# A change to a kernel

A Trainium2 kernel in raw Bass. Each change is traced through the code before it is run; then its result is given, and at the end why.

## The inputs

From the reference program:

~~~python
D_MODEL = 1024
BATCH = 1
SEQ = 1024
DEPTH = 2
DEC_BATCH = 8
DEC_SEQ = 16
PAST_LEN = 256
CHUNK = 64
QBLOCK = 128
N_GROUPS = 4
GROUP_W = D_MODEL // N_GROUPS
MIX_W = N_GROUPS * GROUP_W
EPS = 1e-6
MLA_H = 4
MLA_DN = 64
MLA_DR = 32
MLA_DV = GROUP_W // MLA_H
MLA_R = 128
ROPE_THETA = 10000.0
DIFF_H = 4
DIFF_DH = GROUP_W // (2 * DIFF_H)
SGU_H = 4
SGU_CHUNK = 128
SGU_DC = GROUP_W // SGU_H
GDN_H = 4
GDN_DK = GROUP_W // GDN_H
GDN_DV = GROUP_W // GDN_H
GDN_CONV = 4
GDN_CHUNK = 64
D_FF = 2816
FFN_CONV = 3
T5_BUCKETS = 32
T5_MAX_DIST = 128
IN_COLS = (MLA_H * (MLA_DN + MLA_DR), MLA_R, MLA_DR,
           2 * DIFF_H * DIFF_DH, 2 * DIFF_H * DIFF_DH, 2 * DIFF_H * DIFF_DH,
           GROUP_W, GROUP_W,
           3 * GROUP_W, GROUP_W, GDN_H, GDN_H)
D_IN = sum(IN_COLS)
kernel_name = 'hybrid_streaming_encoder_step'
~~~

The reference program's inputs, by name, type and shape:

~~~text
x_prompt: float32 [1, 1024, 1024]
x_sample: float32 [8, 16, 1024]
cache_mla_latent: float32 [2, 8, 256, 128]
cache_mla_krope: float32 [2, 8, 256, 32]
cache_diff_k: float32 [2, 8, 256, 4, 2, 32]
cache_diff_v: float32 [2, 8, 256, 4, 64]
state_gdn_conv: float32 [2, 8, 3, 768]
state_gdn_s: float32 [2, 8, 4, 64, 64]
state_ffn_conv: float32 [2, 8, 2, 5632]
t5_table: float32 [32, 4]
final_g: float32 [1024]
norm1_g: float32 [2, 1024]
w_in: float32 [2, 1024, 2856]
mla_lat_g: float32 [2, 128]
mla_w_uk: float32 [2, 128, 4, 64]
mla_w_uv: float32 [2, 128, 4, 64]
diff_lam_q1: float32 [2, 32]
diff_lam_k1: float32 [2, 32]
diff_lam_q2: float32 [2, 32]
diff_lam_k2: float32 [2, 32]
diff_sub_g: float32 [2, 64]
sgu_ln_g: float32 [2, 256]
sgu_ln_b: float32 [2, 256]
sgu_w: float32 [2, 4, 128, 128]
sgu_b: float32 [2, 4, 128]
gdn_conv_w: float32 [2, 4, 768]
gdn_a_log: float32 [2, 4]
gdn_dt_bias: float32 [2, 4]
gdn_norm_g: float32 [2, 64]
w_out: float32 [2, 1024, 1024]
norm2_g: float32 [2, 1024]
ffn_w_up: float32 [2, 1024, 5632]
ffn_conv_w: float32 [2, 3, 5632]
ffn_w_down: float32 [2, 2816, 1024]
~~~

## The kernel

This version passes the check below. Parts that the changes do not touch are left out, as marked.

~~~python
from contextlib import ExitStack, contextmanager
import concourse.bass as bass
from concourse import mybir
F32 = mybir.dt.float32
F32R = mybir.dt.float32r
ALU = mybir.AluOpType
ACT = mybir.ActivationFunctionType
AX_X = mybir.AxisListType.X
P = 128
DEPTH = 2
D_MODEL, SEQ, DEC_BATCH, DEC_SEQ, PAST = 1024, 1024, 8, 16, 256
SAMPLE = DEC_BATCH * DEC_SEQ
TOK = SEQ + SAMPLE
KD = D_MODEL // P
TT = TOK // P
PT_TILES = SEQ // P
NB, BLK = 3, TOK // 3
HEADS, HD = 4, 64
MLA_DN, MLA_DR, MLA_R = 64, 32, 128
D_FF = 2816
# ... lines 21 to 26 stand in the diff
MLA_TILES, DIFF_TILES, SGU_TILES, GDN_TILES = 6, 4, 2, 8
MLA_AT, DIFF_AT, SGU_AT, GDN_AT = 0, 6, 10, 12
IN_TILES = 20
PC = {}
_n = 0
for _name, _w in (("norm1_g", KD), ("norm2_g", KD), ("lat_g", 1), ("sub_g", 1), ("gdn_g", 1), ("lam_init", 1),
                  ("one_minus_lam", 1), ("a_log", HEADS), ("dt_bias", HEADS), ("lam_q1", 32), ("lam_k1", 32),
# ... lines 34 to 39 left out
for _name, _w in (("ident", P), ("head_put", 32), ("flip", P), ("flip16", P), ("upto", P),
# ... lines 41 to 47 left out
for _name, _w in (("sel8", DEC_BATCH * 64), ("other8", P), ("first_half", P), ("second_half", P), ("head_get", 4 * P)):
# ... lines 49 to 51 left out
class Link:
    def __init__(self, eng, sem):
        self.eng, self.sem, self.n = eng, sem, 0
    def __call__(self, ins):
        self.n += 1
        ins.then_inc(self.sem, 1)
# ... lines 58 to 64 left out
def ffn_tiles():
    parts = FF_TILES // 2
    tiles, ups = [], 0
# ... lines 68 to 77 left out
def build(nc, d):
    top = ExitStack()
    with top:
        slab = 212736 // 4
        top.enter_context(nc.sbuf_tensor("slab", [P, slab], F32))
        base = nc.sbuf_base - 4 * slab
        used = {}
        def at(name, shape, byte, dtype=F32):
            used[name] = used.get(name, 0) + 1
            size = 4
            for n in shape[1:]:
                size *= n
            byte = int(byte)
            assert byte % 32 == 0 and byte + size <= 4 * slab, (name, byte, size)
            return nc.alloc_sbuf_tensor_at(name if used[name] == 1 else f"{name}_{used[name]}", shape, dtype,
                                           offset=base + byte)
        def R(rows, more=0):
            return 49152 + int(rows * ROW) // 32 * 32 + more
# ... lines 96 to 120 left out
        o_diff = at("o_diff", [P, 2, TOK], R(16))
        gate_b = at("gdn_gate_back", [P, 2, TOK], R(18))
# ... lines 123 to 131 left out
        o_sgu = at("o_sgu", [P, 2, TOK], R(10))
        ss = at("square_sums", [P, NB, BLK], 8576)
        x_keep = nc.dram_tensor("x_keep", (P, KD, TOK), F32, kind="Internal").ap()
        sgu_keep = nc.dram_tensor("sgu_keep", (P, 2, TOK), F32, kind="Internal").ap()
# ... lines 136 to 141 left out
        s_col = at("s_col", [P, PT_TILES, HEADS], R(35, 2176))
        PS = top.enter_context(nc.psum_tensor("PS", [P, 8, 512], F32))
        keep_names = ("w_in0", "w_in1", "w_hi", "w_lo", "x_moved", "kept_out", "out_done", "y_moved")
        lsem = [top.enter_context(nc.semaphore(n)) for n in keep_names]
        w_loaded, (w_hid, w_lod, x_moved, kept_out, out_done, y_moved) = lsem[0:2], lsem[2:]
        def C(name):
            return cst[:, CC[name][0]:CC[name][1]]
        def G(name, a=0, b=None):
            lo, hi = PC[name]
            return par[:, lo + a:(hi if b is None else lo + b)]
        def K8(name, rows, a=0, b=None):
            lo, hi = C8[name]
            rows = rows if isinstance(rows, slice) else slice(0, rows)
            return cst8[rows, lo + a:(hi if b is None else lo + b)]
# ... lines 156 to 165 left out
        def stage(*names):
            with ExitStack() as st:
                sems = [st.enter_context(nc.semaphore(n)) for n in names]
# ... lines 169 to 192 left out
        def w_load(sp, l, n):
# ... lines 194 to 197 left out
            src, w = w_source(l, n)
# ... lines 199 to 245 left out
        def bank(n, b, r=P):
# ... lines 247 to 252 left out
                def _(act):
                    for b in range(NB):
                        if b >= 2:
                            act.wait_ge(sum_ready, b - 1)
                        act.activation(sq[:, b % 2], x[:, :, b * BLK:(b + 1) * BLK], ACT.Square).then_inc(sq_ready, 1)
                    for b in range(NB):
                        act.wait_ge(recip_done, b + 1)
                        act.sqrt(PS[:, b, 0:BLK], PS[:, b, 0:BLK]).then_inc(root_done, 1)
                @block.tensor
                def _(pe):
                    for b in range(NB):
                        pe.wait_ge(sq_ready, b + 1)
                        for k in range(KD):
                            mm = pe.matmul(PS[:, b, 0:BLK], ones[:, :], sq[:, b % 2, k, :],
                                           start=(k == 0), stop=(k == KD - 1))
                        mm.then_inc(sum_ready, 1)
# ... lines 269 to 301 left out
                    def _(sp):
                        sp.dma_start(par[:, :], d["par"][l]).then_inc(pin, 16)
                        for n in range(WSLOTS):
                            w_load(sp, l, n)
                        sp.dma_start(cst[:, :], d["consts"]).then_inc(pin, 16)
                        sp.dma_start(cst8[:, :], d["consts8"]).then_inc(pin, 16)
                        sp.dma_start(x_keep, x[:, :, :]).then_inc(x_moved, 16)
                        for n in range(WSLOTS, 2 * WSLOTS):
                            w_load(sp, l, n)
                        sp.wait_ge(pin, 48)
                        sp.wait_ge(x_moved, 16)
# ... lines 313 to 330 left out
                def _(pe):
                    for b in range(NB):
                        pe.wait_ge(sqr, b + 1)
                        for k in range(KD):
                            mm = pe.matmul(PS[:, b, 0:BLK], ones[:, :], sq[:, b % 2, k, :],
                                           start=(k == 0), stop=(k == KD - 1))
                        mm.then_inc(smr, 1)
# ... lines 338 to 364 left out
                def _(pool):
                    for u in range(0, len(units), 2):
                        rest(pool, u).then_inc(hl, 1)
                    if first:
                        w_low(pool, 0)
                        w_low(pool, 1)
# ... lines 371 to 383 left out
                def _(sp):
                    sp.dma_start(wsT[:, :, :, :], d["sgu_wT"][l]).then_inc(spar, 16)
                    sp.dma_start(ln[:, :, :], d["sgu_ln"][l]).then_inc(spar, 16)
                    sp.dma_start(sb[:, :, :, :], d["sgu_b"][l]).then_inc(spar, 16)
                    for n in range(SV_AT + 4, MLA_W + 4):
                        w_load(sp, l, n)
                    sp.wait_ge(vnr, TT)
                    sp.dma_start(d["o_sv"][l], sv[:, TT - 1, :]).then_inc(so, 16)
                    sp.wait_ge(so, 16)
# ... lines 393 to 409 left out
                def _(pool):
                    for n in range(SU_AT, MLA_W + 2):
                        w_low(pool, n)
# ... lines 413 to 531 left out
                def _(pool):
                    for n in range(MLA_W + 2, OUT_W + 2):
                        w_low(pool, n)
# ... lines 535 to 615 left out
        def diff_stage(l, bias_p, bias_s):
            own = lambda n: "A"
            halves = at("split_rows", [P, 2, 2, TOK], R(24), F32R)
            with stage("prod_ready", "freed_a", "dv_ready", "dv_freed", "lam_link", "lam_exp", "lam_dot", "bias_in",
# ... lines 620 to 643 left out
                def _(pe):
                    products(pe, DQK_W, DIFF_TILES, ready, {"A": fa}, own)
                    token_products(pe, DV_AT, 256, dvr, dvf)
                @block.gpsimd
                def _(pool):
                    for n in range(DQK_W + 2, GDN_W + 1):
                        w_low(pool, n)
                    stack_copies(pool, 0, kq_in, stacked)
                    w_low(pool, GDN_W + 1)
                @block.scalar
                def _(act):
                    w_high(act, DQK_W + 2)
                    act.wait_ge(ldot, 1)
                    act.activation(lam[:, 42:44], lam[:, 40:42], ACT.Exp).then_inc(lexp, 1)
                    for n in range(DIFF_TILES):
                        for b in range(NB):
                            act.wait_ge(ready, n * NB + b + 1)
                            dst = (dkT if n < 2 else dqT)[:, n % 2, b * BLK:(b + 1) * BLK]
                            act.mul(dst, bank(n, b), 1.0 if n < 2 else 32 ** -0.5).then_inc(fa, 1)
                        w_high(act, DQK_W + 3 + n)
                    act.wait_ge(dvr, TT)
                    w_high(act, GDN_W + 1)
                @block.vector
                def _(dve):
# ... lines 668 to 677 left out
                    for n in range(DIFF_TILES):
                        src = (dkT if n < 2 else dqT)[:, n % 2, :]
                        if n >= 2:
                            dve.wait_ge(kept[n % 2], 256)
                        for b in range(NB):
                            cols = slice(b * BLK, (b + 1) * BLK)
                            dve.wait_ge(fa, n * NB + b + 1)
                            dve.tensor_copy(halves[:, n % 2, 0, cols], src[:, cols]).then_inc(high, 1)
                            dve.wait_ge(high, n * NB + b + 1)
                            ins = dve.tensor_tensor(halves[:, n % 2, 1, cols], src[:, cols],
                                                    halves[:, n % 2, 0, cols].bitcast(F32), ALU.subtract)
                        ins.then_inc(split, 1)
# ... lines 690 to 692 left out
        def expand_stage(kT, val, lat_s):
            with stage("wide_ready", "wide_freed", "turned") as (block, (wready, wfreed, tready)):
                @block.tensor
                def _(pe):
                    for pr in range(2):
                        for c in range(2):
                            pe.matmul(PS[:, 2 * pr + c, :], wuk[:, pr * P:(pr + 1) * P],
                                      latT[:, 512 * c:512 * c + 512], start=True, stop=True).then_inc(wready, 1)
                    for t in range(PT_TILES):
                        if t >= 4 and t % 2 == 0:
                            pe.wait_ge(wfreed, t // 2 - 1)
                        pe.matmul(PS[:, 4 + (t // 2) % 2, 256 * (t % 2):256 * (t % 2) + 256],
                                  latT[:, t * P:(t + 1) * P], wuv[:, :], start=True, stop=True).then_inc(wready, 1)
                    pe.transpose(PS[:, 6, 0:P], latT[:, SM], C("ident")).then_inc(tready, 1)
                @block.scalar
                def _(act):
                    for pr in range(2):
                        for c in range(2):
                            act.wait_ge(wready, 2 * pr + c + 1)
                            for e in range(2):
                                act.copy(kT[0:64, 2 * pr + e, 512 * c:512 * c + 512],
                                         PS[64 * e:64 * e + 64, 2 * pr + c, :])
                @block.vector
                def _(dve):
                    for t in range(0, PT_TILES, 2):
                        dve.wait_ge(wready, 4 + t + 2)
                        dve.tensor_copy(val[:, t:t + 2, :], PS[:, 4 + (t // 2) % 2, :].rearrange(
                            "p (a c) -> p a c", a=2)).then_inc(wfreed, 1)
                    dve.wait_ge(tready, 1)
                    dve.tensor_copy(lat_s[:, :], PS[:, 6, 0:P])
                @block.gpsimd
                def _(pool):
                    for hh in range(HEADS):
                        pool.tensor_copy(kT[64:96, hh, :], krT[64:96, 0:SEQ])
                    for half in range(2):
                        cols = slice(64 * half, 64 * half + 64)
                        pool.memset(qT[96:97, :, 0:SEQ].rearrange("p h (i c) -> p h i c", c=P)[:, :, :, cols],
                                    1.0 - half)
                        pool.memset(kT[96:97, :, :].rearrange("p h (i c) -> p h i c", c=P)[:, :, :, cols],
                                    NEG * half)
        ATT_SEMS = ("s_ready", "max_done", "p_done", "r_ready", "p_scaled", "w_ready", "pt_ready", "pt_done", "av_done",
                    "o_done", "att_link")
        def prompt_attention(block, sems, comps, q_of, k_of, v_of, Pb, PTb, stat, bias, o_out, minus_lam=None):
            s_ready, max_done, p_done, r_ready, p_scaled, w_ready, pt_ready, pt_done, av_done, o_done, lnk = sems
            units = [(i, hh) for i in range(PT_TILES) for hh in range(HEADS)]
            U = len(units)
# ... lines 739 to 783 left out
            def _(dve):
                link = Link(dve, lnk)
                def maxima(v):
                    i, hh = units[v]
                    n = P * (i + 1)
                    for c in range(comps):
                        dve.wait_ge(s_ready, comps * v + c + 1)
                        if bias is not None:
                            w = min(n, 256)
                            near = S(v, c)[:, n - w:n]
                            link(dve.tensor_tensor(near, near, bias(hh)[:, 256 - w:256], ALU.add))
                        dve.tensor_reduce(stat[:, 0, v, c:c + 1], S(v, c)[:, 0:n], AX_X, ALU.max,
                                          negate=True).then_inc(max_done, 1)
                maxima(0)
                for v in range(U):
# ... lines 799 to 808 left out
                    if comps == 2:
                        dve.wait_ge(p_scaled, v + 1)
                        dve.scalar_tensor_tensor(out=Pb[:, v % 2, 0, 0:n], in0=Pb[:, v % 2, 1, 0:n],
                                                 scalar=stat[:, 2, v, 1:2], in1=Pb[:, v % 2, 0, 0:n],
                                                 op0=ALU.mult, op1=ALU.add).then_inc(w_ready, 1)
# ... lines 814 to 818 left out
            def _(act):
                def copy_turned(v):
# ... lines 821 to 824 left out
                    act.copy(PTb[:, v % 2, 0:P * (i + 1)], PTP[:, 0:P * (i + 1)]).then_inc(pt_done, 1)
                def copy_out(i):
                    act.wait_ge(av_done, HEADS * (i + 1))
                    act.copy(o_out[:, :, i * P:(i + 1) * P],
                             PS[:, 6 + i % 2, 0:256].rearrange("p (t q) -> p t q", t=2)).then_inc(o_done, 1)
                for v in range(U):
# ... lines 831 to 838 left out
                    if comps == 2:
                        act.wait_ge(r_ready, v + 1)
                        act.mul(Pb[:, v % 2, 0, 0:n], Pb[:, v % 2, 0, 0:n], stat[:, 2, v, 0:1]).then_inc(p_scaled, 1)
                    if v >= 1:
                        copy_turned(v - 1)
                    if hh == 2 and i >= 1:
# ... lines 845 to 948 stand in the diff
            pad = taps - 1
            return pad + SEQ + DEC_BATCH * (pad + DEC_SEQ), pad + SEQ
        def sample_view(row, taps, off, n):
            w, s0 = conv_rows(taps)
            return row[:, s0:w].rearrange("p (b j) -> p b j", b=DEC_BATCH)[:, :, off:off + n]
        def diff_gdn_stage(l, bias):
            pad = GDN_TAPS - 1
            W, S0 = conv_rows(GDN_TAPS)
            L = W - pad
            Pb = at("diff_P", [P, 2, 2, SEQ], R(24))
            PTb = at("diff_PT", [P, SEQ], R(24, 16384))
            stat = at("diff_stat", [P, 3, PT_TILES * HEADS, 2], R(24, 20480))
# ... lines 961 to 965 left out
            att = [(pair, i, e) for pair in range(2) for i in range(PT_TILES) for e in range(2)]
            U = len(att)
            HALF = U // 2
# ... lines 969 to 975 left out
            def turns(i):
                return [slice(t, min(t + 4, i + 1)) for t in range(0, i + 1, 4)]
# ... lines 978 to 991 left out
            with stage(*names) as (block, sems):
# ... lines 993 to 995 left out
                def _(sp):
# ... lines 997 to 1009 left out
                    def projection():
                        for t in range(ITEMS):
# ... lines 1012 to 1015 left out
                            if j == 0 and 0 <= n < 6:
                                sp.wait_ge(cdone, n + 1)
                                sp.dma_start(y_keep[:, n, 0:SEQ], acc[:, 0:SEQ]).then_inc(acc_kept, 16)
# ... lines 1019 to 1021 left out
                            if j == 0 and 6 <= n < GDN_TILES:
                                sp.wait_ge(fa, (n + 1) * NB)
                                sp.dma_start(gate_keep[:, n - 6, :], row[:, n % 2, 0:TOK]).then_inc(row_kept, 16)
# ... lines 1025 to 1082 left out
                def _(pe):
                    def attention():
# ... lines 1085 to 1098 left out
                        def turn(v, j):
                            ts = turns(att[v][1])[j]
# ... lines 1101 to 1151 left out
                def _(dve):
                    def attention():
                        link = Link(dve, dlnk)
                        def maxima(v):
                            pair, i, e = att[v]
                            n = P * (i + 1)
                            w = min(n, 256)
                            for c in range(2):
                                dve.wait_ge(s_ready, 2 * v + c + 1)
                                near = S(c)[:, n - w:n]
                                link(dve.tensor_tensor(near, near, bias[:, 2 * pair + e, 256 - w:256], ALU.add))
                                dve.tensor_reduce(stat[:, 0, v, c:c + 1], S(c)[:, 0:n], AX_X, ALU.max,
                                                  negate=True).then_inc(max_done, 1)
                        maxima(0)
                        yield True
                        for v in range(U):
                            pair, i, e = att[v]
                            n = P * (i + 1)
                            dve.wait_ge(p_done, 2 * (v + 1))
# ... lines 1171 to 1182 stand in the diff
                        dve.tensor_copy(s_col[:, :, :].rearrange("p i (t e) -> p t i e", e=2),
                                        stat[:, 1, :, 0].rearrange("p (t i e) -> p t i e", t=2, e=2))
                        yield True
                    def projection():
                        link = Link(dve, glnk)
                        for t in range(ITEMS):
                            n, j = divmod(t - 26, TILE_ITEMS)
                            if 0 <= n < 6 and j % 2 == 0 and j // 2 < GDN_TAPS:
                                j //= 2
                                r = row[:, n % 2, :]
                                w = G("gdn_conv", n * GDN_TAPS + j, n * GDN_TAPS + j + 1)
# ... lines 1194 to 1199 left out
                                else:
                                    ins = dve.scalar_tensor_tensor(out=acc[:, 0:L], in0=r[:, j:j + L], scalar=w,
                                                                   in1=acc[:, 0:L], op0=ALU.mult, op1=ALU.add)
                                    if j < GDN_TAPS - 1:
                                        link(ins)
                                    else:
                                        ins.then_inc(cdone, 1)
# ... lines 1207 to 1209 left out
                def _(act):
                    def attention():
                        def copy_turned(v, j):
                            ts = turns(att[v][1])[j]
# ... lines 1214 to 1216 left out
                            act.copy(PTb[:, ts.start * P:ts.stop * P],
                                     PS[:, 4, 0:(ts.stop - ts.start) * P]).then_inc(pt_done, 1)
                        def copy_out(m):
                            pair, i = divmod(m, PT_TILES)
                            act.wait_ge(av_done, 2 * (m + 1))
                            act.copy(d_out[:, pair, i * P:(i + 1) * P], PS[:, 5, 0:P]).then_inc(o_done, 1)
# ... lines 1223 to 1241 left out
                    def projection():
                        for t in range(ITEMS):
# ... lines 1244 to 1247 left out
                            if j == 0 and 0 <= u < GDN_TILES * NB:
                                n, b = divmod(u, NB)
                                src = PS[:, 6 + u % 2, 0:BLK]
# ... lines 1251 to 1255 left out
                                if n >= 6:
                                    act.copy(r[:, b * BLK:(b + 1) * BLK], src).then_inc(fa, 1)
                                elif b < 2:
                                    act.copy(r[:, pad + b * BLK:pad + (b + 1) * BLK], src).then_inc(fa, 1)
# ... lines 1260 to 1267 left out
        def gdn_mix_stage(l):
            order = [0, 2, 1, 3]
            LAG = 3
# ... lines 1271 to 1273 left out
            LT = at("decay_gap", [P, HEADS, P], R(22, 2624))
# ... lines 1275 to 1297 left out
            with stage(*names) as (block, sems):
                (s0_in, zeroed, v_zero, g_wide_ready, decay_ready, decay_done, dec_ready, ec_ready, er_done, gap_arg, gap_exp,
                 gap_masked, kv_ready, kb_ready, qd_ready, kbT_ready, kbT_done, gk_ready, nt0_done, qk_done, n0_ready,
                 n0_done, nt_ready, nt_done, n_ready, n_done, inc_ready, sol_done, wT_ready, wT_done, ws_ready,
                 ws_copied, ws_turned, vn_done, st_ready, st_done, o_ready, o_done, ktm_ready, s_out, lnk) = sems
                def levels(t):
                    return 6 if t < PT_TILES else 4
                L = levels(0)
# ... lines 1306 to 1324 left out
                def _(sp):
                    sp.dma_start(x[:, :, :], x_keep).then_inc(x_moved, 16)
                    sp.dma_start(gate_b[:, :, :], gate_keep).then_inc(y_moved, 16)
                    sp.wait_ge(zeroed, 1)
                    for r in range(2):
                        rows = slice(64 * r, 64 * r + 64)
                        sp.dma_start(Sb[rows, :, :, 64 * r:64 * r + 64], d["c_gs"][l, rows]).then_inc(s0_in, 16)
                    sp.wait_ge(st_done, 2 * PT_TILES)
                    for r in range(2):
                        rows = slice(64 * r, 64 * r + 64)
                        sp.dma_start(d["o_gs_p"][l, rows], S[rows, 0, :, 64 * r:64 * r + 64]).then_inc(s_out, 16)
                    sp.wait_ge(st_done, 2 * PT_TILES + 1)
                    for r in range(2):
                        rows = slice(64 * r, 64 * r + 64)
                        sp.dma_start(d["o_gs_s"][l, rows], Sb[rows, :, :, 64 * r:64 * r + 64]).then_inc(s_out, 16)
                    sp.wait_ge(s_out, 64)
                    sp.wait_ge(x_moved, 32)
                    sp.wait_ge(y_moved, 32)
                @block.gpsimd
                def _(pool):
# ... lines 1345 to 1355 left out
                    for b in range(DEC_BATCH):
                        ins = pool.tensor_scalar(ktm[:, b, :], kt[:, PT_TILES % LAG, :], C("batch_of_row")[:, b:b + 1],
# ... lines 1358 to 1360 left out
                def _(pe):
# ... lines 1362 to 1368 left out
                    def prep(t, i):
# ... lines 1370 to 1390 left out
                        elif i == 3:
                            pe.wait_ge(kbT_done, t + 1)
                            for r in range(2):
                                rows = slice(64 * r, 64 * r + 64)
# ... lines 1395 to 1659 left out
                def _(sp):
                    for n in range(OUT_W + 4, FFN_W + 4):
                        w_load(sp, l, n)
# ... lines 1663 to 1714 left out
                def _(pool):
                    for b in range(NB):
                        low(pool, 0, b).then_inc(olp, 1)
                    for n in range(KD):
                        w_low(pool, OUT_W + n + 2)
                        if n >= 2:
                            for b in range(NB):
                                i = NB * (n - 2) + b
                                pool.wait_ge(sqr, i + 1)
                                pool.wait_ge(sqa, i)
                                pool.tensor_tensor(ss[:, b, :], ss[:, b, :], sq[i % 2][:, :], ALU.add).then_inc(sqa, 1)
# ... lines 1726 to 1740 left out
        def ffn_stages(l):
            pad = FFN_TAPS - 1
            W, _ = conv_rows(FFN_TAPS)
            L = W - pad
# ... lines 1745 to 1753 left out
            with stage("aux_in", "up_ready", "up_freed", "down_ready", "added",
# ... lines 1755 to 1760 left out
                def _(sp):
                    sp.dma_start(old[:, :, :], d["c_fconv"][l]).then_inc(aux, 16)
                    for n in range(FFN_W + 4, W_TILES):
                        w_load(sp, l, n)
                    sp.wait_ge(kept, ups)
                    sp.dma_start(d["o_fconv"][l], new[:, :, :]).then_inc(sout, 16)
                    sp.wait_ge(sout, 16)
# ... lines 1768 to 1867 left out
                def _(dve):
# ... lines 1869 to 1902 left out
                    def convolve(c, t):
# ... lines 1904 to 1911 left out
                        for tap in range(1, FFN_TAPS):
                            for a, b in ((0, L // 2), (L // 2, L)):
                                ins = dve.scalar_tensor_tensor(out=acc[:, a:b], in0=row[:, tap + a:tap + b], scalar=w(tap),
# ... lines 1915 to 1937 left out
                    def add(u):
# ... lines 1939 to 1961 left out
        def samples_stage(l, lat_s):
# ... lines 1963 to 1973 left out
            with stage("mla_q_ready", "mla_q_out", "mla_s_ready", "mla_max_done", "mla_p_done", "mla_pn_done",
# ... lines 1975 to 1988 left out
                def _(sp):
                    sp.dma_start(y[:, :, :], y_keep).then_inc(y_moved, 16)
                    sp.wait_ge(y_moved, 16)
# ... lines 1992 to 2080 left out
                def _(act):
                    def latent():
                        yield True
                        yield True
                        for u in range(4):
# ... lines 2086 to 2094 left out
                            act.copy(mPT[:, u % 2, 0:PAST], PS[:, 3, 0:PAST])
                            act.copy(mPT[0:DEC_SEQ, u % 2, PAST:384], PS[0:DEC_SEQ, 3, PAST:384]).then_inc(ptd, 1)
                            yield True
                            yield True
                        yield True
                    def diff():
                        yield True
                        for b in range(DEC_BATCH):
                            act.wait_ge(dmx, b + 1)
                            if b >= 2:
# ... lines 2105 to 2110 stand in the diff
                                act.wait_ge(dav, b - 1)
                            act.copy(WT[:, b % 2, 0:2, :].rearrange("p a c -> p (a c)"), PS[:, 2, 0:128])
                            act.copy(WT[0:DEC_SEQ, b % 2, 2, :], PS[0:DEC_SEQ, 2, 128:192]).then_inc(wd, 1)
                            yield True
# ... lines 2115 to 2120 stand in the diff
                        link = Link(dve, mlnk)
                        def maximum(u):
                            dve.wait_ge(msr, u + 1)
                            dve.tensor_reduce(mstat[:, 0, u:u + 1], PS[:, 5 + u % 2, 0:KEYS], AX_X, ALU.max,
                                              negate=True).then_inc(mmx, 1)
                        dve.tensor_copy(qrs[64:96].rearrange("p b h q -> p h b q"),
                                        qT[64:96, :, SM].rearrange("p h (b q) -> p h b q", b=DEC_BATCH))
# ... lines 2128 to 2147 left out
                        dve.tensor_copy(o_mla[:, :, SM], PS[:, 5, 0:256].rearrange("p (t q) -> p t q", t=2))
                        yield True
                    def diff():
# ... lines 2151 to 2156 left out
                        for t in range(2):
                            for hc in range(4):
                                ins = dve.tensor_scalar(
# ... lines 2160 to 2162 left out
                        ins.then_inc(qd, 1)
# ... lines 2164 to 2179 left out
                        for e in range(2):
                            rows = slice(64 * e, 64 * e + 64)
# ... lines 2182 to 2191 left out
                def _(sp):
                    sp.dma_start(fg[:, :], d["final_g"]).then_inc(fin, 16)
                    sp.wait_ge(fin, 16)
# ... lines 2195 to 2197 left out
                def _(sp):
                    sp.dma_start(d["o_y"], yT[:, :, :]).then_inc(yo, 16)
                    sp.wait_ge(yo, 16)
        with stage("const_in", "hot_ready", "t5_out", "t5_stored", "t5_read", "flip_ready", "setup_link") as (
                block, (const_in, hot_ready, t5_out, t5_stored, t5_read, flip_ready, lnk)):
            if True:
# ... lines 2204 to 2210 left out
                def _(sp):
# ... lines 2212 to 2218 left out
                    for h in range(HEADS):
                        src = bass.AP(d["t5_far"].tensor, h * 512 + 129, [[1, P], [1, 256]])
                        sp.dma_start(fl[:, h * 256:(h + 1) * 256], src).then_inc(t5_read, 16)
                    for h in range(HEADS):
                        for c in range(2):
                            r = 32 * h + 16 * c
                            src = bass.AP(d["t5_far"].tensor, h * 512 + 113, [[1, 16], [1, 256]])
                            sp.dma_start(fl[r:r + 16, 1024:1280], src).then_inc(t5_read, 16)
                            src = bass.AP(d["t5_far"].tensor, h * 512 + 369, [[1, 16], [1, 16]])
                            sp.dma_start(fl[r:r + 16, 1280:1296], src).then_inc(t5_read, 16)
                    sp.wait_ge(lnk, 2)
# ... lines 2230 to 2233 left out
                def _(pe):
                    pe.wait_ge(const_in, 64)
                    pe.matmul(PS[0:HEADS, 0, :], t5[:, :], hot[:, :], start=True, stop=True).then_inc(hot_ready, 1)
                    pe.wait_ge(t5_read, 16 * 20)
                    for c in range(2):
                        pe.matmul(PS[:, 1 + c, :], C("flip"), fl[:, 512 * c:512 * c + 512], start=True, stop=True)
                    pe.matmul(PS[:, 3, 0:272], C("flip16"), fl[:, 1024:1296], start=True, stop=True).then_inc(flip_ready, 1)
                @block.vector
                def _(dve):
# ... lines 2243 to 2250 left out
                    dve.tensor_copy(bias_p[:, :, :], PS[:, 1:3, :].rearrange("p a (h c) -> p (a h) c", c=256)).then_inc(lnk, 1)
# ... lines 2252 to 2254 left out
                    dve.wait_ge(lnk, 1)
                    dve.tensor_scalar(bias_p[0:64, :, 192:256], bias_p[0:64, :, 192:256], NEG, None, ALU.add).then_inc(lnk, 1)
        with nc.Fori(0, DEPTH) as l:
# ... lines 2258 to 2269 left out
            PTb = at("mla_PT", [P, 2, SEQ], R(19.8))
            stat = at("mla_stat", [P, 3, PT_TILES * HEADS, 1], R(21.6))
            with stage(*ATT_SEMS, "caches", "tail_done") as (block, (*sems, caches, tail_done)):
                @block.sync
                def _(sp):
                    sp.dma_start(o_diff[:, :, :], d_out[:, :, :]).then_inc(kept_out, 16)
# ... lines 2276 to 2279 left out
                    for t in range(2):
                        sp.dma_start(cache_dk[:, :, t, PAST:KEYS],
                                     d["o_dk"][l][:, t, SM].rearrange("p (b j) -> p b j", b=DEC_BATCH)).then_inc(caches, 16)
# ... lines 2283 to 2285 left out
                    sp.wait_ge(kept_out, 32)
                    sp.dma_start(own_v[:, :, :], d["o_dv"][l][:, TT - 1, :].rearrange("(b j) c -> j b c", b=DEC_BATCH)
# ... lines 2288 to 2291 left out
                def _(pool):
                    pool.tensor_copy(cache_lT[:, :, PAST:KEYS], latT[:, SM].rearrange("p (b j) -> p b j", b=DEC_BATCH)
                                     ).then_inc(tail_done, 1)
                    pool.wait_ge(tail_done, 1)
                    pool.wait_ge(kept_out, 32)
                    pool.tensor_copy(cache_kr[64:96, :, PAST:KEYS],
                                     krT[64:96, SM].rearrange("p (b j) -> p b j", b=DEC_BATCH))
                prompt_attention(block, sems, 1, lambda hh, i, r: qT[0:r, hh, i * P:(i + 1) * P],
# ... lines 2300 to 2311 stand in the diff
        y_stage()
def layouts(a):
    import numpy as np
    c = np.ascontiguousarray
    o = {}
    o["xT"] = c(np.concatenate([a["x_prompt"].reshape(SEQ, D_MODEL), a["x_sample"].reshape(SAMPLE, D_MODEL)])
                .T.reshape(KD, P, TOK).transpose(1, 0, 2))
    def tiled(w):
        L, K, N = w.shape
# ... lines 2321 to 2327 left out
    cols = [q[..., 0:64].reshape(DEPTH, D_MODEL, 256), q[..., 64:96].reshape(DEPTH, D_MODEL, P),
            swapped(q[..., 64:96]).reshape(DEPTH, D_MODEL, P), w[:, :, 384:512], kr, swapped(kr), zero,
            w[:, :, 544:800], w[:, :, 800:1056], w[:, :, 1312:1568], w[:, :, 1824:2592], w[:, :, 2592:2848]]
# ... lines 2331 to 2366 left out
    put("sub_g", np.tile(a["diff_sub_g"], (1, 2))[:, :, None])
    put("gdn_g", np.tile(a["gdn_norm_g"], (1, 2))[:, :, None])
# ... lines 2369 to 2384 left out
    row, col = i[:, None], i[None, :]
# ... lines 2386 to 2419 left out
    inv = (np.float32(10000.0) ** (-np.arange(0, 32, 2, dtype=np.float32) / np.float32(32))).astype(np.float32)
# ... lines 2421 to 2428 left out
def program(nc, arrays):
# ... lines 2430 to 2434 left out
    d["t5_far"] = nc.dram_tensor("t5_by_distance", (HEADS, 512), F32, kind="Internal").ap()
# ... lines 2436 to 2467 left out
~~~

## The check

Each version is built for the chip and then run in the instruction-level simulator with its race detector on. The run must end, and the outputs must be finite and agree with the reference within bounds. A version can fail by a data race, a semaphore race, a deadlock, NaN or inf, wrong values, a read of memory that it has not written, or a refusal by the build. The simulator fills memory that was never written with NaN and refuses most reads of bytes that still belong to an earlier tile.

## Change 1, to the kernel above

~~~diff
--- before.py
+++ after.py
@@ -21,6 +21,7 @@
 FF_TILES = D_FF // P
 GDN_TAPS, FFN_TAPS = 4, 3
 EPS = 1e-6
+SUB_EPS = 1e-5
 RING = 3
 NEG = -1e30
 SM = slice(SEQ, TOK)
@@ -845,104 +846,107 @@
                         copy_out(i - 1)
                 copy_turned(U - 1)
                 copy_out(PT_TILES - 1)
-        def head_norm_stage(src, tiles, div, eps, scale_of, base=8, gate=None, prepare=None, silu=False, sums_of=None):
-            SLOTS, BACK = 4, 5
+        def head_norm_stage(parts, div, eps, prepare=None, sums_of=None, late=(), load=None):
+            tiles, BACK = len(parts), 5
             rows = 2 * tiles
-            sq = at("head_sq", [P, SLOTS, BLK], R(base))
-            inv = at("head_inv", [8, NB, BLK], R(base + 2))
-            eps_s = at("eps_s", [HEADS, TOK], R(base + 3))
+            SLOTS, PER = 2 * tiles, NB
+            sq = at("head_sq", [P, SLOTS, BLK], R(24))
+            inv = at("head_inv", [8, NB, BLK], R(27))
+            col = at("head_col", [P, TT, 8], R(28))
+            eps_c = at("head_eps", [P, TT, 8], R(28, 288))
             with stage("sq_ready", "sum_ready", "back_ready", "norm_done", "head_link", "recip_done", "root_done",
-                       "silu_done", "eps_ready", "eps_done") as (
-                    block, (sq_ready, sum_ready, back_ready, norm_done, lnk, recip_done, root_done, silu_done,
-                            eps_ready, eps_done)):
-                if gate is not None:
-                    @block.sync
-                    def _(sp):
-                        sp.dma_start(o_sgu[:, :, :], sgu_keep).then_inc(kept_out, 16)
-                        sp.wait_ge(kept_out, 48)
-                def part(ap, n, b):
-                    return ap[:, n, b * BLK:(b + 1) * BLK]
+                       "turned", "row_done", "silu_done", "eps_done") as (
+                    block, (sq_ready, sum_ready, back_ready, norm_done, lnk, recip_done, root_done, turned, row_done,
+                            silu_done, eps_done)):
+                gates = [g for _, _, g in parts if g is not None]
+                def part(ap, b):
+                    return ap[:, b * BLK:(b + 1) * BLK]
                 def walk(sums, back):
                     sums(0)
                     for b in range(NB):
                         if b + 1 < NB:
                             sums(b + 1)
                         back(b)
+                if load is not None:
+                    @block.sync
+                    def _(sp):
+                        load(sp)
                 @block.scalar
                 def _(act):
                     def squares(b):
-                        for n in range(tiles):
+                        for n, (src, _, _) in enumerate(parts):
                             u = b * tiles + n
-                            if u >= SLOTS:
-                                act.wait_ge(sum_ready, u - SLOTS + 1)
-                            act.activation(sq[:, u % SLOTS, :], part(src, n, b), ACT.Square).then_inc(sq_ready, 1)
-                        if gate is not None and b == 1:
-                            for n in range(tiles):
-                                act.activation(gate[:, n, :], gate[:, n, :], ACT.Silu).then_inc(silu_done, 1)
+                            if n == 0 and b >= 2:
+                                act.wait_ge(sum_ready, b - 1)
+                            act.activation(sq[:, u % SLOTS, :], part(src, b), ACT.Square).then_inc(sq_ready, 1)
+                        if b == 1:
+                            for g in gates:
+                                act.activation(g, g, ACT.Silu).then_inc(silu_done, 1)
                     def root(b):
                         act.wait_ge(recip_done, b + 1)
-                        act.sqrt(inv[0:rows, b, :], inv[0:rows, b, :]).then_inc(root_done, 1)
-                    if silu:
-                        for n in range(tiles):
-                            act.activation(src[:, n, :], src[:, n, :], ACT.Silu).then_inc(silu_done, 1)
-                            act.wait_ge(silu_done, n + 1)
-                    if sums_of is not None:
-                        act.wait_ge(eps_ready, 1)
-                        act.activation(eps_s[:, 0:SEQ], PS[0:HEADS, 6:8, :].rearrange("p a b -> p (a b)"), ACT.Square,
-                                       scale=eps ** 0.5).then_inc(eps_done, 1)
+                        cols = col[:, PER * b:PER * (b + 1), 0:rows]
+                        act.sqrt(cols, cols).then_inc(root_done, 1)
+                        act.wait_ge(turned, b + 1)
+                        act.copy(inv[0:rows, b, :], PS[0:rows, 1 + b % 2, 0:BLK]).then_inc(row_done, 1)
                     walk(squares, root)
-                    if silu:
-                        for n in range(tiles, 6):
-                            act.activation(src[:, n, :], src[:, n, :], ACT.Silu)
+                    for src in late:
+                        act.activation(src, src, ACT.Silu)
                 @block.tensor
                 def _(pe):
                     def sums(b):
-                        for n in range(tiles):
-                            u = b * tiles + n
-                            pe.wait_ge(sq_ready, u + 1)
-                            pe.matmul(PS[0:rows, b, 0:BLK], C("head_put")[:, 8 * n:8 * n + rows], sq[:, u % SLOTS, :],
-                                      start=(n == 0), stop=(n == tiles - 1)).then_inc(sum_ready, 1)
+                        pe.wait_ge(sq_ready, (b + 1) * tiles)
+                        for t in range(PER):
+                            for n in range(tiles):
+                                u = b * tiles + n
+                                at_t = (PER * b + t) * 8
+                                mm = pe.matmul(PS[:, 0, at_t:at_t + rows], sq[:, u % SLOTS, t * P:(t + 1) * P],
+                                               C("head_put")[:, 8 * n:8 * n + rows], start=(n == 0), stop=(n == tiles - 1))
+                        mm.then_inc(sum_ready, 1)
                     def back(b):
                         pe.wait_ge(root_done, b + 1)
+                        if b >= 2:
+                            pe.wait_ge(row_done, b - 1)
+                        for t in range(PER):
+                            mm = pe.transpose(PS[0:rows, 1 + b % 2, t * P:(t + 1) * P], col[:, PER * b + t, 0:rows],
+                                              C("ident"))
+                        mm.then_inc(turned, 1)
+                        pe.wait_ge(row_done, b + 1)
                         for n in range(tiles):
                             u = b * tiles + n
                             if u >= BACK:
                                 pe.wait_ge(norm_done, u - BACK + 1)
-                            pe.matmul(PS[:, NB + u % BACK, 0:BLK], K8("head_get", rows, n * P, (n + 1) * P),
+                            pe.matmul(PS[:, 3 + u % BACK, 0:BLK], K8("head_get", rows, n * P, (n + 1) * P),
                                       inv[0:rows, b, :], start=True, stop=True).then_inc(back_ready, 1)
-                    if sums_of is not None:
-                        for i in range(PT_TILES):
-                            mm = pe.transpose(PS[0:HEADS, 6 + i // 4, i % 4 * P:(i % 4 + 1) * P], sums_of[:, i, :],
-                                              C("ident"))
-                        mm.then_inc(eps_ready, 1)
                     walk(sums, back)
                 @block.vector
                 def _(dve):
                     link = Link(dve, lnk)
+                    link(dve.memset(eps_c[:, :, :], eps))
                     if sums_of is not None:
-                        link(dve.memset(eps_s[:, SM], eps))
+                        link(dve.memset(eps_c[:, PT_TILES, 0:HEADS], SUB_EPS))
+                        e = eps_c[:, 0:PT_TILES, 0:HEADS]
+                        link(dve.tensor_tensor(e, sums_of[:, :, :], sums_of[:, :, :], ALU.mult))
+                        link(dve.tensor_scalar(e, e, SUB_EPS, None, ALU.mult))
                     if prepare is not None:
                         prepare(dve, link)
                     def invert(b):
-                        dve.wait_ge(sum_ready, (b + 1) * tiles)
-                        s = inv[0:rows, b, :]
-                        if sums_of is None:
-                            link(dve.tensor_scalar(s, PS[0:rows, b, 0:BLK], 1.0 / div, eps, ALU.mult, ALU.add))
-                        else:
-                            dve.wait_ge(eps_done, 1)
-                            link(dve.scalar_tensor_tensor(out=s, in0=PS[0:rows, b, 0:BLK], scalar=1.0 / div,
-                                                          in1=eps_s[:, b * BLK:(b + 1) * BLK], op0=ALU.mult, op1=ALU.add))
+                        dve.wait_ge(sum_ready, b + 1)
+                        ts = slice(PER * b, PER * (b + 1))
+                        s = col[:, ts, 0:rows]
+                        sums = PS[:, 0, PER * b * 8:PER * (b + 1) * 8].rearrange("p (t h) -> p t h", h=8)[:, :, 0:rows]
+                        link(dve.scalar_tensor_tensor(out=s, in0=sums, scalar=1.0 / div, in1=eps_c[:, ts, 0:rows],
+                                                      op0=ALU.mult, op1=ALU.add))
                         dve.reciprocal(s, s).then_inc(recip_done, 1)
                     def apply(b):
-                        for n in range(tiles):
+                        for n, (src, scale, gate) in enumerate(parts):
                             u = b * tiles + n
                             dve.wait_ge(back_ready, u + 1)
-                            ins = dve.scalar_tensor_tensor(out=part(src, n, b), in0=part(src, n, b), scalar=scale_of(n),
-                                                           in1=PS[:, NB + u % BACK, 0:BLK], op0=ALU.mult, op1=ALU.mult)
+                            ins = dve.scalar_tensor_tensor(out=part(src, b), in0=part(src, b), scalar=scale,
+                                                           in1=PS[:, 3 + u % BACK, 0:BLK], op0=ALU.mult, op1=ALU.mult)
                             if gate is not None:
                                 link(ins)
-                                dve.wait_ge(silu_done, n + 1)
-                                ins = dve.tensor_tensor(part(src, n, b), part(src, n, b), part(gate, n, b), ALU.mult)
+                                dve.wait_ge(silu_done, len(gates))
+                                ins = dve.tensor_tensor(part(src, b), part(src, b), part(gate, b), ALU.mult)
                             ins.then_inc(norm_done, 1)
                     walk(invert, apply)
         def conv_rows(taps):
@@ -1171,12 +1175,12 @@
                             link(dve.reciprocal(stat[:, 2, v, 1:2], stat[:, 1, v, 1:2]))
                             link(dve.tensor_scalar(stat[:, 2, v, 1:2], stat[:, 2, v, 1:2], stat[:, 1, v, 0:1], minus_lam,
                                                    ALU.mult, ALU.mult))
-                            if v + 1 < U:
-                                maxima(v + 1)
-                            yield True
                             dve.scalar_tensor_tensor(out=Pb[:, v % 2, 0, 0:n], in0=Pb[:, v % 2, 1, 0:n],
                                                      scalar=stat[:, 2, v, 1:2], in1=Pb[:, v % 2, 0, 0:n],
                                                      op0=ALU.mult, op1=ALU.add).then_inc(w_ready, 1)
+                            if v + 1 < U:
+                                maxima(v + 1)
+                            yield True
                             yield True
                             for _ in turns(i):
                                 yield True
@@ -2105,6 +2109,9 @@
                                 act.wait_ge(wr, b - 1)
                             act.activation(dP[:, b % 2, :], PS[:, b % 2, 0:KEYS], ACT.Exp, bias=dstat[:, 0, b:b + 1],
                                            accum_out=dstat[:, 1, b:b + 1]).then_inc(dpd, 1)
+                            if b == DEC_BATCH - 1:
+                                act.wait_ge(y_moved, 16)
+                                act.activation(y[:, 0, :], y[:, 0, :], ACT.Silu)
                             yield True
                             act.wait_ge(wr, b + 1)
                             if b >= 2:
@@ -2115,6 +2122,8 @@
                             yield True
                         yield True
                     weave(latent(), diff())
+                    for n in range(1, 4):
+                        act.activation(y[:, n, :], y[:, n, :], ACT.Silu)
                 @block.vector
                 def _(dve):
                     def latent():
@@ -2300,12 +2309,17 @@
                                  lambda hh, at, w, r: kT[0:r, hh, at:at + w],
                                  lambda hh, t: val[:, t, hh * HD:(hh + 1) * HD], Pb, PTb, stat, None, o_mla)
             samples_stage(l, lat_s)
-            head_norm_stage(o_diff, 2, HD, 1e-5, lambda n: G("sub_g"), base=24, sums_of=s_col,
+            head_norm_stage([(y[:, n, :], HD ** -0.5 if n < 2 else 1.0, None) for n in range(4)], 1.0, EPS,
+                            late=(y[:, 4, :], y[:, 5, :]))
+            gdn_mix_stage(l)
+            def gather_sgu(sp):
+                sp.dma_start(o_sgu[:, :, :], sgu_keep).then_inc(kept_out, 16)
+                sp.wait_ge(kept_out, 48)
+            head_norm_stage([(o_diff[:, n, :], G("sub_g"), None) for n in range(2)]
+                            + [(y[:, n, :], G("gdn_g"), gate_b[:, n, :]) for n in range(2)], HD, EPS, sums_of=s_col,
                             prepare=lambda dve, link: link(dve.tensor_tensor(G("sub_g"), G("sub_g"),
-                                                                             G("one_minus_lam"), ALU.mult)))
-            head_norm_stage(y, 4, 1.0, 1e-6, lambda n: HD ** -0.5 if n < 2 else 1.0, base=24, silu=True)
-            gdn_mix_stage(l)
-            head_norm_stage(y[:, 0:2, :], 2, HD, EPS, lambda n: G("gdn_g"), base=24, gate=gate_b)
+                                                                             G("one_minus_lam"), ALU.mult)),
+                            load=gather_sgu)
             out_stage(l)
             ffn_stages(l)
             clear(lsem)
~~~

### Trace

1. Hunks in order.
- H1 adds `SUB_EPS = 1e-5`.
- H2 rewrites `head_norm_stage`. `parts` replaces src/scale/gate. `sq` has `2*tiles` slots at R(24), `inv` is at R(27), and `col` and `eps_c` are new at R(28). Sums go token-major into PSUM bank 0, transposes into banks 1/2, back products into banks 3..7. New semaphores are `turned` and `row_done`; `eps_ready` goes.
- H3 moves the `w_ready` combine in `diff_gdn_stage` ahead of `maxima(v + 1)`.
- H4 and H5 move the Silu of `y[:, 0..3]` to the scalar queue of `samples_stage`.
- H6 normalises q/k first, runs `gdn_mix_stage`, then one merged norm of `o_diff` and `y[:, 0:2]`.

2. Shapes. TOK = 1152, BLK = 384, TT = 9, PER = 3, so PER·P = BLK. Both calls have tiles = 4, rows = 8, SLOTS = 8. `ROW` is left out; a row of TOK fp32 is 4608 B. On that size `sq` takes 8·384·4 = 12288 B, below 3·4608 = 13824, so it ends before R(27). `inv` is 3·384·4 = 4608 B, ending at R(28). `col` is 9·8·4 = 288 B and `eps_c` starts at +288, a multiple of 32. The old `inv` and `eps_s` ended at R(28), so 576 B past it are newly used; which names live there is left out.

3. Slots of `sq`. u = 4b + n gives slots 0–3 for b = 0, 4–7 for b = 1, 0–3 again for b = 2. The reuse waits `act.wait_ge(sum_ready, b - 1)` = 1. That increment rides on the last matmul of `sums(0)`, and the Trainium skill, "PSUM — Partial Sum Buffer", states that matmuls start and complete in program order. The reuse is closed.

4. Accumulation in bank 0. `at_t = (PER * b + t) * 8` gives 0, 8, 16 for b = 0, 24, 32, 40 for b = 1, and 48, 56, 64 for b = 2, ending at column 72. The n loop is innermost, so each group runs start to stop before the next `start=True`. A later start clears bits and leaves data, so finished sums survive. Operands are lhsT [128, 128], rhs [128, 8], output [128, 8], all legal.

5. Order of each engine under `walk`:
- PE: sums(0), sums(1), back(0), sums(2), back(1), back(2).
- DVE: invert(0), invert(1), apply(0), invert(2), apply(1), apply(2).
- ACT: squares(0), squares(1), root(0), squares(2), root(1), root(2).

6. Does a VectorE read of bank 0 overlap a TensorE write of bank 0? Before the change block b used `PS[0:rows, b, 0:BLK]`, one bank per block. Now every block writes `PS[:, 0, at_t:at_t + rows]`.
- `invert(0)` waits only `dve.wait_ge(sum_ready, b + 1)` = 1, then reads `PS[:, 0, 0:24]` on all 128 partitions.
- `sums(1)` waits only `pe.wait_ge(sq_ready, (b + 1) * tiles)` = 8, then writes `PS[:, 0, 24:48]` on all 128 partitions.
- `sq_ready` reaches 8 through squares(1), whose wait is skipped for b < 2, so it depends on nothing from VectorE.
- The first PE wait that depends on VectorE is `pe.wait_ge(root_done, b + 1)` in back(0), issued after sums(1).

No semaphore orders the read against the write in either direction. The columns are disjoint, but the same page states that two engines on one bank and quadrant collide whether or not the columns differ. This is an unordered same-bank pair in the first trip of the first call.

7. Does it repeat? `invert(1)` reads columns 24:48 after `sum_ready` ≥ 2. `sums(2)` writes 48:72 after back(0), whose waits are `root_done` ≥ 1, `row_done` ≥ 1, and then `sq_ready` ≥ 12. Those follow `recip_done` ≥ 1, which is invert(0) only. Nothing carries `recip_done` ≥ 2 to PE before sums(2), so a second unordered pair exists. `invert(2)` meets no later write of bank 0.

8. Banks 1/2. The transposes of b write bank 1 + b % 2; `act.copy` waits `turned` ≥ b + 1. The reuse of bank 1 at b = 2 waits `row_done` ≥ 1. The transposes read `col` after `root_done` ≥ b + 1, which sits on the sqrt itself. The back matmul reads `inv` after `row_done` ≥ b + 1. Each pair has its wait.

9. Banks 3..7. u runs 0..11; u = 5 reuses bank 3 after `norm_done` ≥ 1, u = 11 reuses bank 4 after `norm_done` ≥ 7. The increment is on the last instruction of each unit, with `link(ins)` before the gate multiply.

10. Any cycle? back(0) needs root(0), which needs invert(0) and `turned` 1, given inside back(0) before its `row_done` wait. squares(2) needs `sum_ready` 1. back(1) at u = 5 needs apply(0), which needs invert(1) and `back_ready` 1..4, all earlier. invert(2) needs sums(2), issued before back(1). The gate wait `silu_done` ≥ 2 is met inside squares(1). Every wait can be met.

11. Values in the merged call. `eps_c` is filled with EPS; columns 0:4 of tile 8 get 1e-5 and those of tiles 0..7 get s²·1e-5, matching the old Square with `scale=eps ** 0.5`. Columns 0:4 belong to `o_diff`, given `head_put` block n maps to rows 2n, 2n+1 as the old four-tile call used it. The four writes are chained by `link`, whose tail is left out. Whether `gdn_mix_stage` overwrites R(16) (`o_diff`) or `s_col`, live across it, is decided in omitted lines; the printed `LT` at R(22, 2624) touches neither.

12. H3. The combine now directly follows `link(dve.tensor_scalar(stat[:, 2, v, 1:2], ...))`, which produces its scalar and is linked. The reuse of `Pb[:, v % 2]` by later units is guarded in omitted lines. The number of yields per v is unchanged, so the weave keeps its pace.

13. H4/H5. The first Silu waits `y_moved` ≥ 16, the count the sync queue already waits for after the `y_keep` load; the later three follow that wait on the same queue and write other rows. They are read in the next stage. The `late` Silus on `y[:, 4]`, `y[:, 5]` touch rows no part uses. `kept_out` ≥ 48 still follows the third DMA, since the gather keeps its place after `gdn_mix_stage`.

14. Weighing. The steps on slots, banks 1–7 and deadlock close on printed waits; steps 2 and 11 leave omitted layouts open. The fault shown by printed lines is the bank 0 pair of steps 6 and 7: no order exists on any schedule, and it arises in the first `head_norm_stage` call, before the merged call's layout questions matter. With ScalarE feeding sums(1) while VectorE starts invert(0), the two accesses also fall close in time. The forecast is a PSUM bank conflict reported as a data race.

Verdict before the run: it fails with a data race (chance of passing: 17 in 100).

### Result

The version failed with a data race.

~~~text
PsumBankConflict: PSUM bank conflict (core 0): DVE READ(PS) and the earlier PE WRITE(PS) both use PSUM bank 0, partitions 0-31, and nothing orders them: the earlier instruction is PE instruction #2865 and engine DVE is only synchronized with PE instructions through #2856.
Prior Instruction I-6644 :  PE Matmult out=[dt.float32@PS_set+40:[[4096, 128], [1, 8]]] in=[dt.float32@cst_55_set+128:[[1390, 128], [1, 8]], dt.float32@head_sq_6586_set+1792:[[3072, 128], [1, 128]]] start_tensor_calc=True stop_tensor_calc=False tile_size=(128, 128) tile_position=(0, 0) 
Current Instruction I-6701 : DVE TensorScalarPtr wait:S[sum_ready]>=1 out=[dt.float32@head_col_6588_set:[[72, 128], [1, 24]]] in=[dt.float32@PS_set:[[4096, 128], [1, 24]], 1, dt.float32@head_eps_6589_set:[[72, 128], [1, 24]]] op0=AluOpType.mult reverse0=False op1=AluOpType.add reverse1=False apply_transpose=False is_tensor_scalar_addr=False is_scalar_tensor_tensor=True is_tensor_tensor_scan=False negate_second_output=False  update:S[head_link]++1
Prior Instruction Traceback:
  File
~~~

## Trying a fix

Step 6 found this: DVE READ is `invert(0)` over columns 0:24; the PE WRITE at +40, PE #2865, is `sums(1)`, ninth matmul past #2856, the last of `sums(0)`. Step 7 gives the second pair. `sums` must await `recip_done`.

~~~diff
--- before.py
+++ after.py
@@ -896,4 +896,6 @@
                     def sums(b):
                         pe.wait_ge(sq_ready, (b + 1) * tiles)
+                        if b >= 1:
+                            pe.wait_ge(recip_done, b)
                         for t in range(PER):
                             for n in range(tiles):
~~~

`sums(1)` now follows `invert(0)` and `sums(2)` follows `invert(1)`, so both bank 0 pairs are ordered. No cycle arises: `invert(b - 1)` needs only `sum_ready` at b, from sums issued before the new wait. No bytes or increments are added. The remaining risk is what the early stop hid: 576 bytes newly used past R(28), and `o_diff` and `s_col` kept live across `gdn_mix_stage`, whose left-out layouts decide it. Chance of passing: 77 in 100.

The patched version passed the check.

The run confirms that `pe.wait_ge(recip_done, b)` clears the reported conflict and that no deadlock or wrong value follows in the simulator; the patched version was not run on a chip. It cures the fault and keeps every line of the change, giving up the overlap of `sums(b)` with `invert(b - 1)`. The forecast's layout doubts, with its 576 bytes past R(28), rested on left-out lines and did not come true.

## Why change 1 failed

The rule is in the Trainium skill, "PSUM — Partial Sum Buffer": two engines on one bank and 32-partition quadrant collide even at disjoint columns. The kernel before the change was safe because it used `PS[0:rows, b, 0:BLK]`, one bank per block.

A chip would be harmed whenever the two accesses overlap in time: that page reports status 1004 and wrong data for the colliding reader (not run here).

The trace in hindsight. Step 6 decided it and holds: it named the reported pair before the run.

Step 7's second pair holds by the code, but no run reported it: the failing run stopped at the first, and the patched version orders both with one wait.

Step 2 rested on a guessed `ROW`. Steps 11, 12 and 13 rested on left-out lines, and step 14's closeness in time was a guess. The patched version keeps the SBUF layout, the merged call, the earlier combine and the moved Silus as the change wrote them, and it passed, so none of those doubts became a failure in the check.

To carry over. When a change packs the matmul outputs of several pipelined blocks into different columns of one PSUM bank, check whether each VectorE or ScalarE access to one block, read or write, is ordered by semaphores, directly or through a chain, against the other blocks' matmuls into the same bank and quadrant. Disjoint columns within one bank and quadrant give no protection.
